# A change to a kernel

A Trainium2 kernel in raw Bass. Each change is traced through the code before it is run; then its result is given, and at the end why.

## The inputs

From the reference program:

~~~python
D_MODEL = 1024
BATCH = 1
SEQ = 1024
DEPTH = 1
DEC_BATCH = 8
DEC_SEQ = 1
PAST_LEN = 8192
PAGE_SIZE = 128
POOL_WIDTH = D_MODEL // 2
POOL_WINDOWS = (2, 4, 8, 16)
N_POOL_GROUPS = len(POOL_WINDOWS)
POOL_GROUP_DIM = POOL_WIDTH // N_POOL_GROUPS
POOL_STATE_LEN = max(POOL_WINDOWS) - 1
N_HEADS = 8
QK_NOPE_DIM = 64
QK_ROPE_DIM = 32
QK_HEAD_DIM = QK_NOPE_DIM + QK_ROPE_DIM
V_HEAD_DIM = 64
MLA_WIDTH = N_HEADS * V_HEAD_DIM
Q_LORA_RANK = 384
KV_LORA_RANK = 256
MIX_WIDTH = POOL_WIDTH + MLA_WIDTH
IN_WIDTH = POOL_WIDTH + Q_LORA_RANK + KV_LORA_RANK + QK_ROPE_DIM
D_FF = 2816
CONV_WIDTH = 3
CONV_STATE_LEN = CONV_WIDTH - 1
ROPE_BASE = 10000.0
RMS_EPS = 1e-6
Q_BLOCK = 128
kernel_name = "hymba_pool_mla_convffn_step"
~~~

The reference program's inputs, by name, type and shape:

~~~text
x_prompt: float32 [1, 1024, 1024]
x_sample: float32 [8, 1, 1024]
cache_ckv: float32 [1, 640, 128, 256]
cache_kpe: float32 [1, 640, 128, 32]
state_pool: float32 [1, 8, 15, 512]
state_conv: float32 [1, 8, 2, 2816]
page_table: int32 [8, 64]
g_mix: float32 [1, 1024]
w_in: float32 [1, 1024, 1184]
g_q_a: float32 [1, 384]
w_uq: float32 [1, 384, 768]
g_qn: float32 [1, 80]
g_kv_a: float32 [1, 256]
w_uk: float32 [1, 256, 8, 64]
g_kn: float32 [1, 80]
w_uv: float32 [1, 256, 8, 64]
w_pool: float32 [1, 4, 128, 128]
s_pool: float32 [1, 512]
g_out: float32 [1, 1024]
w_o: float32 [1, 1024, 1024]
g_ffn: float32 [1, 1024]
w_gate: float32 [1, 1024, 2816]
w_up: float32 [1, 1024, 2816]
conv_w: float32 [1, 3, 2816]
conv_b: float32 [1, 2816]
w_down: float32 [1, 2816, 1024]
~~~

## The kernel

This version passes the check below. Parts that the changes do not touch are left out, as marked.

~~~python
from contextlib import ExitStack
import math
import numpy as np
import concourse.bass as bass
from concourse import mybir
F32 = mybir.dt.float32
F32R = mybir.dt.float32r
I32 = mybir.dt.int32
ALU = mybir.AluOpType
ACT = mybir.ActivationFunctionType
AX = mybir.AxisListType
P = 128
D = 1024
DC = D // P
SEQ = 1024
NB = 8
PAST = 8192
PAGE = 128
TOK = SEQ + NB
NT = SEQ // P + 1
PT = NT - 1
PW = D // 2
WINDOWS = (2, 4, 8, 16)
HIST = max(WINDOWS) - 1
NH, DN, DR, DV = 8, 64, 32, 64
DH = DN + DR
HR = DR // 2
# ... lines 28 to 61 left out
    def sem(self, name):
        return SEMAPHORES.alloc(self.nc, f"{self.tag}_{name}")
POST = [(0, 1, 0) for _ in range(NT)]
class Steps:
    def __init__(self, eng, sem, base=None):
        self.eng, self.sem, self.n, self.base = eng, sem, 0, base
# ... lines 68 to 82 left out
def inputs_and_heads(nc, io, keep):
    ORDER = [0, 1, PT, *range(2, PT)]
# ... lines 85 to 91 stand in the diff
        c = Ctx(nc, stack, "in")
        w_more = c.sb("w_raw", [P, 3, INW])
# ... lines 94 to 97 left out
        sample = w_more[0:NB, 0, :]
# ... lines 99 to 133 left out
        keep.counts = c.at("counts", [P, 4, 16], F32, free_raw + 4480)
        averaged, counts_in = keep.averaged, keep.counts_in = c.sem("averaged"), c.sem("counts_in")
# ... lines 136 to 143 left out
        w_hi_done, w_lo_done = c.sem("w_hi_done"), c.sem("w_lo_done")
# ... lines 145 to 148 left out
        hi_done, lo_done = c.sem("hi_done"), c.sem("lo_done")
        u_kept, q_kept, kv_kept = c.sem("u_kept"), c.sem("q_kept"), c.sem("kv_kept")
        projected = c.sem("projected")
# ... lines 152 to 154 left out
        roped = c.sem("roped")
# ... lines 156 to 158 left out
        keep.projected, keep.u_out, keep.kpe_out, keep.state_kept = projected, u_out, kpe_out, state_kept
        keep.u_kept, keep.q_kept, keep.kv_kept, keep.w_kv_in = u_kept, q_kept, kv_kept, w_kv_in
        keep.q_turned, keep.kv_turned, keep.stored_kv = q_turned, kv_turned, stored_kv
        keep.roped, keep.w_lo_done, keep.pages_in = roped, w_lo_done, pages_in
# ... lines 163 to 166 left out
        def _(sp):
            def load_x(i):
                if i >= 2:
                    sp.wait_ge(xn_done, i - 1)
                sp.dma_start(x[:, i % 2, :], x_rows[i]).then_inc(x_in[i % 2], 16)
            load_x(0)
            load_x(1)
            sp.dma_start(keep.ident[:], io["ident"]).then_inc(ident_in, 16)
            for k in range(DC):
# ... lines 176 to 182 stand in the diff
            for t, name in ((keep.w_uk, "w_uk"), (keep.w_uv, "w_uv")):
                sp.dma_start(t[:], io[name][0].rearrange("(c p) h d -> p c (h d)", p=P)).then_inc(w_kv_in, 16)
            sp.dma_start(io["new_pool_sample"][0, :, 0:HIST - 1, :], io["state_pool"][0, :, 1:HIST, :])\
# ... lines 186 to 193 stand in the diff
                    sp.dma_start(keep.counts[:], io["counts"]).then_inc(counts_in, 16)
                if n == 3:
                    sp.wait_ge(u_out, pos[PT] + 1)
                    sp.wait_ge(kpe_out, pos[PT] + 1)
# ... lines 198 to 213 left out
                sp.wait_ge(roped, n + 1)
                sp.dma_start(dst("kpe", DR), keep.kpe[0:rows, i, :]).then_inc(stored_pe, 16)
# ... lines 216 to 222 left out
        def _(act):
# ... lines 224 to 233 left out
            def stats_sample():
                act.wait_ge(s_in, 16)
                guess(NB, x_s, PT).then_inc(s_guessed, 1)
# ... lines 237 to 242 left out
            def hi(n):
                for half in range(2):
                    act.wait_ge(x_turned, 2 * n + half + 1)
                    if n >= 2:
                        act.wait_ge(projected, n - 1)
                    nc.scalar.activation(hT_hi[:, n % 2, 4 * half:4 * half + 4, :],
                                         tr[:, half, :].rearrange("p (c t) -> p c t", t=P),
                                         ACT.Copy).then_inc(hi_done, 1)
            def pool_inputs(n):
# ... lines 252 to 260 left out
                else:
                    nc.scalar.activation(u_nat[0:NB, n % 2, :], sample[:, 0:PW], ACT.Copy).then_inc(u_out, 1)
            def latents(n):
                i = ORDER[n]
                b, rows = (i + 1) % 2, P if i < PT else NB
                if i < PT:
                    act.wait_ge(projected, i + 1)
                    cq, ckv = out[:, b, 1, 0:RQ], out[:, b, 2, 0:RK]
                else:
                    act.wait_ge(s_kept, 1)
                    cq, ckv = sample[:, PW:PW + RQ], sample[:, PW + RQ:PW + RQ + RK]
                if n == NT - 1:
                    pool_inputs(n)
                    heads.keys_hi(act)
                step(nc.scalar.activation(junk[0:rows, 0:RQ], cq, ACT.Square, accum_out=ssl[0:rows, n, 0:1]))
                step(nc.scalar.activation(junk[0:rows, 0:RK], ckv, ACT.Square, accum_out=ssl[0:rows, n, 1:2]))
                step(nc.scalar.activation(lnl[0:rows, n, 0:1], ssl[0:rows, n, 0:1], ACT.Ln, bias=eps[0:rows], scale=1.0 / RQ))
                step(nc.scalar.activation(lnl[0:rows, n, 1:2], ssl[0:rows, n, 1:2], ACT.Ln, bias=eps[0:rows], scale=1.0 / RK))
                nc.scalar.activation(gl[0:rows, n, :], lnl[0:rows, n, :], ACT.Exp, scale=-0.5).then_inc(gl_done, 1)
                if n < NT - 1:
                    pool_inputs(n)
            def kept(n):
                kept_u(n)
                kept_latents(n)
            def kept_u(n):
                i, bu = ORDER[n], POST[n][0]
                act.wait_ge(u_turned, n + 1)
                if n == 0:
                    act.wait_ge(w_lo_done, DC)
                    act.wait_ge(s_projected, 1)
                if i < PT:
                    nc.scalar.activation(keep.uT[:, :, HIST + i * P:HIST + (i + 1) * P],
                                         tr[:, bu, :].rearrange("p (g t) -> p g t", t=P), ACT.Copy).then_inc(u_kept, 1)
                else:
                    nc.scalar.activation(keep.usT[:, :, :, HIST],
                                         tr[:, bu, :].rearrange("p (g t) -> p g t", t=P)[:, :, 0:NB],
                                         ACT.Copy).then_inc(u_kept, 1)
            def kept_latents(n):
                i, bq, bk = ORDER[n], POST[n][1], POST[n][2]
                cols = slice(i * P, (i + 1) * P)
                act.wait_ge(q_turned, n + 1)
                nc.scalar.activation(keep.cqT[:, :, cols], tr[:, bq, 0:RQ].rearrange("p (g t) -> p g t", t=P),
                                     ACT.Copy).then_inc(q_kept, 1)
                act.wait_ge(kv_turned, n + 1)
                nc.scalar.activation(keep.ckvT[:, :, cols], tr[:, bk, 0:RK].rearrange("p (g t) -> p g t", t=P),
                                     ACT.Copy).then_inc(kv_kept, 1)
            def keep_state():
                act.wait_ge(state_turned, 1)
                nc.scalar.activation(keep.usT[:, :, :, 0:HIST],
                                     tr[:, 1, :].rearrange("p (g n) -> p g n", n=P)[:, :, 0:NB * HIST]
                                     .rearrange("p g (b r) -> p g b r", r=HIST), ACT.Copy).then_inc(state_kept, 1)
# ... lines 312 to 326 stand in the diff
            hi(2)
            latents(0)
            stats(3)
            latents(1)
            kept(0)
            for i in range(2, PT):
                if i == 3:
                    kept(pos[PT])
                if i + 1 < PT:
# ... lines 336 to 346 stand in the diff
            heads.scalar(act, lambda: kept_u(NT - 1), lambda: kept_latents(NT - 1))
        @block.tensor
        def _(pe):
            pe.wait_ge(ident_in, 16)
            def x_unit(n, half):
                if half == 0:
                    pe.wait_ge(xn_done, n + 1)
                free(half)
                for j in range(4):
                    k = 4 * half + j
                    last = nc.tensor.transpose(tr[:, half, j * P:(j + 1) * P], xn[:, n % 2, k * P:(k + 1) * P],
                                               keep.ident[:])
                last.then_inc(x_turned, 1)
                user[half] = (lo_done, 2 * n + half + 1)
            user = [None, None]
            def free(bank):
                if user[bank]:
                    pe.wait_ge(*user[bank])
# ... lines 365 to 384 left out
            def post_unit(n, which):
                bank = POST[n][which]
# ... lines 387 to 391 left out
                free(bank)
                for j in range(m):
                    last = nc.tensor.transpose(tr[:, bank, j * P:(j + 1) * P], src[:, j * P:(j + 1) * P],
                                               keep.ident[:])
                last.then_inc(turned, 1)
# ... lines 397 to 406 stand in the diff
                if k == DC - 1:
                    last.then_inc(projected, 1)
            def turn_state():
                pe.wait_ge(state_in, 16)
                free(1)
                for g in range(4):
                    last = nc.tensor.transpose(tr[:, 1, g * P:g * P + NB * HIST], state[:, g * P:(g + 1) * P],
# ... lines 414 to 433 stand in the diff
                for k in range(DC):
                    part(i, k)
                    if i <= 3:
                        if k < 3:
                            post_unit((pos[0], pos[PT])[i - 2], k)
                        elif k < 5:
                            x_unit(i + 1, k - 3)
                        else:
                            post_unit(pos[i - 1], k - 5)
# ... lines 443 to 454 left out
        def _(dve):
# ... lines 456 to 465 left out
            def norm_sample():
                at = slice(PT, NT)
                dve.wait_ge(s_guessed, 1)
                step(nc.vector.tensor_scalar(tx[0:NB, at], ssx[0:NB, at], 1.0 / D, EPS, ALU.mult, ALU.add))
                step(newton_rsqrt(nc.vector, step, rx[0:NB, at], tx[0:NB, at], gx[0:NB, at], lnx[0:NB, at]))
                nc.vector.tensor_scalar(x_s, x_s, rx[0:NB, at], None, ALU.mult).then_inc(s_normed, 1)
            def scale_sample():
                dve.wait_ge(s_turned, 1)
                nc.vector.tensor_tensor(sT[:], tr[:, 0, 0:DC * NB].rearrange("p (c t) -> p c t", t=NB),
                                        g_mix[:].unsqueeze(2).to_broadcast([P, DC, NB]), ALU.mult).then_inc(s_scaled, 1)
            def lo(n):
                for half in range(2):
                    dve.wait_ge(hi_done, 2 * n + half + 1)
                    nc.vector.tensor_tensor(hT_lo[:, n % 2, 4 * half:4 * half + 4, :],
                                            tr[:, half, :].rearrange("p (c t) -> p c t", t=P),
                                            hT_hi[:, n % 2, 4 * half:4 * half + 4, :].bitcast(F32),
                                            ALU.subtract).then_inc(lo_done, 1)
            def latents(n):
# ... lines 484 to 509 left out
                if n >= 1:
                    dve.wait_ge(roped, n)
# ... lines 512 to 518 stand in the diff
                dve.wait_ge(w_in[k], 16)
                nc.vector.scalar_tensor_tensor(out=w_lo[:, k, :], in0=w_raw[k], scalar=g_mix[:, k:k + 1],
# ... lines 521 to 533 stand in the diff
            lo(2)
            latents(0)
            norm_x(3)
            latents(1)
            for i in range(2, PT):
                if i + 1 < PT:
                    lo(i + 1)
# ... lines 541 to 547 left out
        def _(pool):
# ... lines 549 to 552 left out
            pool.wait_ge(w_lo_done, 2)
# ... lines 554 to 557 left out
            def rotate(n):
# ... lines 559 to 567 left out
                nc.gpsimd.tensor_tensor(keep.kpe[:, i, HR:DR], rot[:, 2, :], rot[:, 3, :], ALU.add).then_inc(roped, 1)
# ... lines 569 to 616 left out
class Heads:
    HALF = 512
    def __init__(self, nc, io, keep, c, tr, out):
        self.nc, self.io, self.keep, self.T, self.out = nc, io, keep, tr, out
        self.w_uq = c.at("w_uq", [P, RQ // P, NH * DH], F32, keep.base)
        at, piece = keep.heads_at, 4 * DH
# ... lines 623 to 632 left out
        self.w_pool = place("w_pool", [P, 4, P])
        self.s_pool = place("s_pool", [P, 4])
# ... lines 635 to 637 left out
        self.sq_q = place("sq_q", [P, NH * DH])
# ... lines 639 to 642 left out
        at = keep.spare_at
# ... lines 644 to 653 left out
        half = keep.mixT_at + 4 * 4 * TOK
        self.u_hi = [c.at(f"{n}_hi", [P, RK // P, NH * DN], F32R, half + 8 * D * i) for i, n in enumerate(("uk", "uv"))]
        self.u_lo = [c.at(f"{n}_lo", [P, RK // P, NH * DN], F32R, half + 8 * D * i + 4 * D) for i, n in enumerate(("uk", "uv"))]
        self.u_raw = [keep.w_uk, keep.w_uv]
        self.s_raw = keep.latT[:, 1:5, SEQ:SEQ + DH]
        self.s_q, self.s_k = self.s_raw[:, 0:2, :], self.s_raw[:, 2:4, :]
        small = keep.latT[:, 0, SEQ:SEQ + 32]
        self.s_ss, self.s_mean, self.s_log, self.s_guess, self.s_rs = (small[:, 4 * n:4 * n + 4] for n in range(5))
        self.s_score = small[:, 20:22]
# ... lines 663 to 669 stand in the diff
        self.consts, self.w_uq_in = c.sem("consts"), c.sem("w_uq_in")
        self.w_split = c.sem("w_split")
        self.w_halved = c.sem("w_halved")
        self.lat_hi_done, self.lat_lo_done = c.sem("lat_hi_done"), c.sem("lat_lo_done")
        self.projected, self.units, self.unit_out = c.sem("projected"), c.sem("units"), c.sem("unit_out")
        self.squared, self.summed, self.guessed = c.sem("squared"), c.sem("summed"), c.sem("guessed")
        self.q_scaled, self.k_ready, self.rotated = c.sem("q_scaled"), c.sem("k_ready"), c.sem("rotated")
        self.act_step, self.dve_step, self.pool_step = c.sem("act_step"), c.sem("dve_step"), c.sem("pool_step")
        self.gains = c.sem("gains")
# ... lines 679 to 684 stand in the diff
        units = [(0, 0)]
# ... lines 686 to 698 stand in the diff
        nc, io, keep, consts = self.nc, self.io, self.keep, self.consts
        col = lambda ap, a, n: ap[0, a:a + n].rearrange("(p o) -> p o", o=1)
        sp.wait_ge(keep.projected, PT)
        with nc.allow_non_contiguous_dma(reason="gains as columns, a few hundred values"):
            for j, name in enumerate(("g_qn", "g_kn")):
                sp.dma_start(self.g_col[0:DN + HR, j:j + 1], col(io[name], 0, DN + HR)).then_inc(consts, 16)
                sp.dma_start(self.g_col[DN + HR:DH, j:j + 1], col(io[name], DN, HR)).then_inc(consts, 16)
            sp.dma_start(self.s_pool[:], io["s_pool"][0].rearrange("(g p) -> p g", p=P)).then_inc(consts, 16)
        sp.dma_start(self.w_pool[:], io["w_pool"][0].rearrange("g c d -> c g d")).then_inc(consts, 16)
        for j, name in enumerate(("g_qn", "g_kn")):
            sp.dma_start(self.g_row[:, j, 0:DN + HR], row_broadcast(io[name], DN + HR)).then_inc(consts, 16)
        sp.dma_start(keep.causal[:], io["causal"]).then_inc(keep.mask_in, 16)
    def project_first(self, pe, between):
        nc, keep, w_uk, w_uq = self.nc, self.keep, self.keep.w_uk, self.w_uq
        cols, Q, K, G = slice(0, P), self.Q(0), self.K(0), 4 * DH
        for sem in (keep.u_out, keep.kpe_out, keep.q_kept, keep.kv_kept):
# ... lines 715 to 724 left out
        last = self.keys_sample()
        last.then_inc(self.projected, 1)
# ... lines 727 to 731 left out
        nc, keep, cols = self.nc, self.keep, slice(SEQ, SEQ + 32)
# ... lines 733 to 738 left out
        nc, keep, cols = self.nc, self.keep, slice(SEQ, SEQ + 32)
# ... lines 740 to 756 left out
    def project_queries(self, pe, i, k):
# ... lines 758 to 766 left out
        if k == RQ // P - 1:
            last.then_inc(self.projected, 1)
    def latent_product(self, out, i, which):
        nc, cols, h, l = self.nc, slice(i * P, (i + 1) * P), self.lat_hi[i % 2], self.lat_lo
        hi, lo = self.u_hi[which], self.u_lo[which]
# ... lines 772 to 775 left out
    def tensor(self, pe):
        nc, keep, T, number, units = self.nc, self.keep, self.T, self.number, self.units
        dT, w_pool = keep.uT, self.w_pool
        def bank(n):
            if n >= 2:
                pe.wait_ge(self.unit_out, n - 1)
            else:
                for sem in (keep.u_kept, keep.q_kept, keep.kv_kept):
                    pe.wait_ge(sem, NT)
            return T[:, n % 2, :]
        def values(i):
# ... lines 787 to 794 left out
            last.then_inc(units, 1)
        def turn(i, u):
            t = bank(number[i, u])
            src = (self.k_nat if u < 3 else self.q_nat)[:, i % 2]
            if u == 1:
                pe.wait_ge(self.k_ready, i + 1)
            if u == 3:
                pe.wait_ge(self.rotated, i + 1)
            for j in range(4):
# ... lines 804 to 814 stand in the diff
        values(0)
        for i in range(1, PT - 1):
# ... lines 817 to 823 left out
            turn(i - 1, 4)
# ... lines 825 to 831 stand in the diff
            last.then_inc(units, 1)
# ... lines 833 to 854 stand in the diff
    def queries_hi(self, act):
        nc, G = self.nc, 4 * DH
        act.wait_ge(self.w_uq_in, 16)
        for k in range(RQ // P):
            for g in range(2):
                nc.scalar.activation(self.uq_hi[2 * k + g], self.w_uq[:, k, g * G:(g + 1) * G], ACT.Copy)\
                  .then_inc(self.w_halved, 1)
    def latents_hi(self, act, i):
        for sem in (self.keep.q_kept, self.keep.kv_kept):
            act.wait_ge(sem, self.keep.pos[i] + 1)
        if i >= 3:
            act.wait_ge(self.units, self.number[i - 2, 0] + 1)
            act.wait_ge(self.projected, i - 1)
        self.nc.scalar.activation(self.lat_hi[i % 2][:], self.lat[:, :, i * P:(i + 1) * P], ACT.Copy)\
          .then_inc(self.lat_hi_done, 1)
    def scalar(self, act, keep_last_u, keep_last_latents):
        nc, keep, T, number = self.nc, self.keep, self.T, self.number
        sq_q, sq_k, sq_e, kpe_ss, s_pool = self.sq_q, self.sq_k, self.sq_e, self.kpe_ss, self.s_pool
        step = Steps(act, self.act_step)
        def squares(i):
            act.wait_ge(self.projected, i + 1)
# ... lines 876 to 881 left out
            act.wait_ge(keep.roped, keep.pos[i] + 1)
            nc.scalar.activation(sq_e[:], keep.kpe[:, i, :], ACT.Square,
                                 accum_out=kpe_ss[:, i:i + 1]).then_inc(self.squared, 1)
        def guesses(i):
            act.wait_ge(self.summed, i + 1)
            if i >= 1:
                act.wait_ge(self.k_ready, i)
            step(nc.scalar.activation(self.log[:], self.mean[:], ACT.Ln))
            nc.scalar.activation(self.guess[:], self.log[:], ACT.Exp, scale=-0.5).then_inc(self.guessed, 1)
        def keep_units(i, us):
            for u in us:
                n = number[i, u]
                act.wait_ge(self.units, n + 1)
                t = T[:, n % 2, :]
                heads = t[0:DH, :].rearrange("p (h t) -> p h t", t=P)
                hs = slice(4 * ((u - 1) % 2), 4 * ((u - 1) % 2) + 4)
                cols = slice(i * P, (i + 1) * P)
                if u == 0:
                    nc.scalar.activation(keep.v[:, i, :], t[:, :], ACT.Copy).then_inc(self.unit_out, 1)
                elif u < 3:
                    nc.scalar.activation(keep.kT[:, hs, cols], heads, ACT.Copy).then_inc(self.unit_out, 1)
                else:
                    if i == 0 and u == 3:
                        act.wait_ge(self.gains, 1)
                    nc.scalar.activation(keep.qT[:, hs, cols], heads, ACT.Copy,
                                         scale=self.gqk_col[:]).then_inc(self.unit_out, 1)
# ... lines 908 to 910 left out
        nc.scalar.activation(self.s_k[:, :, 0:DN], self.S_K().rearrange("p (h d) -> p h d", h=2), ACT.Copy)\
          .then_inc(self.s_copied, 1)
        nc.scalar.activation(self.u_hi[1][:], self.u_raw[1][:], ACT.Copy).then_inc(self.w_halved, 1)
# ... lines 914 to 931 stand in the diff
            nc.scalar.activation(self.s_sq, self.s_raw, ACT.Square).then_inc(self.s_squared, 1)
        def guess_sample():
            act.wait_ge(self.s_summed, 1)
            step(nc.scalar.activation(self.s_log, self.s_mean, ACT.Ln))
            nc.scalar.activation(self.s_guess, self.s_log, ACT.Exp, scale=-0.5).then_inc(self.s_guessed, 1)
        for i in range(1, PT - 1):
            squares(i)
            if i == 1:
                nc.scalar.activation(self.s_q, self.S_Q(), ACT.Copy).then_inc(self.s_copied, 1)
                keep_units(0, (0,))
                act.wait_ge(self.averaged, PT)
            keep_units(i, (0,))
            keep_units(i - 1, (1,))
            if i + 2 < PT:
# ... lines 946 to 951 stand in the diff
                guess_sample()
            keep_units(i - 1, (3, 4))
        squares(PT - 1)
# ... lines 955 to 977 stand in the diff
        self.nc.vector.tensor_tensor(self.u_lo[0][:], self.u_raw[0][:], self.u_hi[0][:].bitcast(F32), ALU.subtract)\
# ... lines 979 to 993 left out
    def vector(self, dve):
        nc, keep = self.nc, self.keep
        sq_q, sq_k, kpe_ss, ss, mean, log, guess, rs = (self.sq_q, self.sq_k, self.kpe_ss, self.ss, self.mean, self.log,
                                                        self.guess, self.rs)
        g_row, q_nat, k_nat, s_sum = self.g_row, self.q_nat, self.k_nat, self.s_sum
        step = Steps(dve, self.dve_step)
        def rows():
            dve.wait_ge(keep.pages_in, 16 * 12)
            nc.vector.tensor_scalar(keep.index[:], keep.pages[:], float(PAGE // 8), keep.sub_row[:], ALU.mult, ALU.add)
            step(nc.vector.tensor_copy(g_row[:, :, DN + HR:DH], g_row[:, :, DN:DN + HR]))
            step(nc.vector.scalar_tensor_tensor(out=g_row[:, 0, :], in0=g_row[:, 0, :], scalar=SCALE,
                                                in1=g_row[:, 1, :], op0=ALU.mult, op1=ALU.mult))
# ... lines 1006 to 1020 left out
        def scale_heads(i):
# ... lines 1022 to 1025 left out
            if i >= 2:
                dve.wait_ge(self.units, self.number[i - 2, 4] + 1)
# ... lines 1028 to 1033 left out
            if i == 1:
                dve.wait_ge(keep.roped, NT)
# ... lines 1036 to 1039 left out
            nc.vector.tensor_tensor(k_nat[:, b, :, DN:DH], keep.kpe[:, i:i + 1, :].to_broadcast([P, NH, DR]),
                                    rk.to_broadcast([P, NH, DR]), ALU.mult).then_inc(self.k_ready, 1)
# ... lines 1042 to 1045 left out
            last.then_inc(self.q_scaled, 1)
        def sample_windows():
            dve.wait_ge(keep.state_kept, 1)
            dve.wait_ge(keep.u_kept, NT)
            for g, w in enumerate(WINDOWS):
                last = nc.vector.tensor_reduce(s_sum[:, g, :], keep.usT[:, g, :, HIST + 1 - w:HIST + 1], AX.X, ALU.add)
            step(last)
            for g, w in enumerate(WINDOWS):
# ... lines 1054 to 1108 stand in the diff
        def rotate(i):
            pool.wait_ge(self.q_scaled, i + 1)
            a, b_ = q_nat[:, i % 2, :, DN:DN + HR], q_nat[:, i % 2, :, DN + HR:DH]
            cos = keep.cos[:, i:i + 1, :].to_broadcast([P, NH, HR])
            sin = keep.sin[:, i:i + 1, :].to_broadcast([P, NH, HR])
# ... lines 1114 to 1120 left out
        def rotate_sample():
            pool.wait_ge(self.s_scaled, 1)
            a, b_, rot = self.s_q[:, :, DN:DN + HR], self.s_q[:, :, DN + HR:DH], self.s_rot
            cos, sin = (t[:, PT:PT + 1, :].to_broadcast([P, 2, HR]) for t in (keep.cos, keep.sin))
# ... lines 1125 to 1127 left out
            step(nc.gpsimd.tensor_tensor(rot[:, 3], a, sin, ALU.mult))
            nc.gpsimd.tensor_tensor(a, rot[:, 0], rot[:, 1], ALU.subtract)
# ... lines 1130 to 1137 stand in the diff
        c = Ctx(nc, stack, "at")
        causal = keep.causal
# ... lines 1140 to 1144 left out
        S = c.ps("S", [P, 4 * 512])
        T = c.ps("T", [P, 2, 512])
# ... lines 1147 to 1149 left out
        turned, kept = c.sem("turned"), c.sem("kept")
# ... lines 1151 to 1163 left out
        start, before, holder, at = [], [], [-1] * 4, 0
# ... lines 1165 to 1178 left out
        units, first_unit, end_unit, normed_at, number = [], [], [], [], {}
# ... lines 1180 to 1463 left out
        at = bass.IndirectOffsetOnAxis(ap=keep.index[:, b * CHUNKS + n:b * CHUNKS + n + 1], axis=0)
# ... lines 1465 to 1467 left out
def cache_and_merge(nc, io, keep):
    START, PACE = 36, 7
    with ExitStack() as stack:
        c = Ctx(nc, stack, "ca")
        slot_in = keep.slot_in
        lat, kpe = keep.lat, keep.kpe_ring
# ... lines 1474 to 1485 left out
        hi = c.at("hi", [P, 2, 2, 2, P], F32R, split)
        lo = c.at("lo", [P, 2, 2, 2, P], F32R, split + 4 * D)
# ... lines 1488 to 1523 left out
        spare = kpe_sq[:].rearrange("p k d -> p (k d)")
# ... lines 1525 to 1534 left out
        KS = banks[:, 0:4, :].rearrange("p (t a) n -> p t a n", a=2)
        KK, SQ = KS[:, :, 0, :], KS[:, :, 1, :]
        TT, KP, CT = banks[:, 4:6, :], banks[:, 6, :], banks[:, 7, :]
        topT, spread = CT[0:NH, RK:RK + P], CT[:, RK + P:RK + P + NH]
        OUT, T = KS, TT
# ... lines 1540 to 1547 left out
        turned, hi_done, lo_done = c.sem("turned"), c.sem("hi_done"), c.sem("lo_done")
        keyed, squared, summed, scored = c.sem("keyed"), c.sem("squared"), c.sem("summed"), c.sem("scored")
        averaged, guessed, maxed, reduced = c.sem("averaged"), c.sem("guessed"), c.sem("maxed"), c.sem("reduced")
# ... lines 1551 to 1589 left out
        keep.half_done, keep.h_lo_done, keep.x1_half, keep.x1_stored = half_done, h_lo_done, x1_half, stored
        keep.tiles_stored = [16 * len(range(n, NT, XS)) for n in range(XS)]
# ... lines 1592 to 1595 left out
        def _(sp):
            def load_m(i):
                sp.dma_start(m[i % 3][:], keep.mixed_dram[:, :, i * P:(i + 1) * P]).then_inc(m_in[i % 3], 16)
            def load_x(i):
                sp.dma_start(x[i % XS][:], x_rows[i]).then_inc(x_in[i % XS], 16)
# ... lines 1601 to 1669 left out
        def sequences(eng, body, last=None):
# ... lines 1671 to 1950 left out
        def _(act):
# ... lines 1952 to 1980 left out
            def split_w_o(j):
# ... lines 1982 to 1985 left out
                nc.scalar.activation(w_o_hi[:, k, g * 512:(g + 1) * 512], w_raw[g][:], ACT.Copy,
                                     scale=keep.g_out[:, k:k + 1]).then_inc(w_o_hi_done, 1)
# ... lines 1988 to 2327 left out
class GateAndUp:
    def __init__(self, nc, io, keep, c):
        self.nc, self.io, self.keep = nc, io, keep
        at, newc_size = keep.after_uv, (4 * FC * (2 + NB) + 31) // 32 * 32
        self.free = at + newc_size + 4 * FC * TOK
        keep.newc = c.at("newc", [P, FC, 2 + NB], F32, at)
        keep.gT = c.at("gT", [P, FC, TOK], F32, at + newc_size)
# ... lines 2335 to 2348 left out
        self.rows = keep.gT[0:20, FC - 3:FC, :].rearrange("p c t -> p (c t)")[:, 0:FF]
        self.G, self.U = keep.banks[:, 5:8, 0:F3], keep.banks[:, 0:3, 0:F3]
        self.T = keep.banks[:, 3, 0:FC * 20].rearrange("p (f n) -> p f n", f=FC)
        self.raw_in = [c.sem("gate_in"), c.sem("up_in")]
        self.hi_done = [c.sem("gate_hi"), c.sem("up_hi")]
        self.lo_done = [c.sem("gate_lo"), c.sem("up_lo")]
        self.ready = [c.sem("gate_ready"), c.sem("up_ready")]
        self.rows_in, self.turned, self.kept, self.padded = (c.sem("rows_in"), c.sem("taps_turned"), c.sem("taps_kept"),
                                                             c.sem("padded"))
# ... lines 2358 to 2360 left out
        keep.down_in = [c.sem(f"down_in{n}") for n in range(2)]
        keep.mlp = self
# ... lines 2363 to 2371 left out
        io, keep, rows = self.io, self.keep, self.rows
# ... lines 2373 to 2384 left out
        nc, keep, GU = self.nc, self.keep, (self.G, self.U)
# ... lines 2386 to 2417 left out
    def hi(self, act, kind, n_in):
        act.wait_ge(self.raw_in[kind], n_in)
        self.nc.scalar.activation(self.w_hi[kind], self.raw[kind], ACT.Copy).then_inc(self.hi_done[kind], 1)
    def scalar(self, act, before_last_exp):
        nc, keep = self.nc, self.keep
# ... lines 2423 to 2425 left out
        for sem, n in zip(keep.x1_stored, keep.tiles_stored):
# ... lines 2427 to 2443 left out
    def lo(self, dve, kind, f):
        dve.wait_ge(self.hi_done[kind], f + 1)
        self.nc.vector.tensor_tensor(self.w_lo[kind], self.raw[kind], self.w_hi[kind].bitcast(F32),
                                     ALU.subtract).then_inc(self.lo_done[kind], 1)
    def vector(self, dve, first_lo, second_w_lo):
        nc, keep = self.nc, self.keep
# ... lines 2450 to 2453 left out
        for sem, n in zip(keep.x1_stored, keep.tiles_stored):
# ... lines 2455 to 2516 left out
class Down:
# ... lines 2518 to 2528 left out
        self.nc, self.io, self.keep = nc, io, keep
# ... lines 2530 to 2547 left out
        self.T = [banks[:, a, :] for a in (0, 1)]
# ... lines 2549 to 2554 left out
        self.w_hi_done, self.w_lo_done, self.g_hi_done, self.g_lo_done = (
            c.sem("down_hi_done"), c.sem("down_lo_done"), c.sem("g_hi_done"), c.sem("g_lo_done"))
# ... lines 2557 to 2584 left out
    def gpsimd(self, pool):
        io, keep, y, y_s, RUNS = self.io, self.keep, self.y, self.y_s, self.RUNS
        self.tokens_lo(pool)
        def load_x(q):
            if q == 0:
                pool.wait_ge(self.new_kept, len(self.NEW))
                pool.dma_start(io["new_conv_prompt"][0, 0], self.new_rows[0:2, :]).then_inc(self.new_stored, 16)
                pool.dma_start(io["new_conv_sample"][0, :, 1, :], self.new_rows[2:2 + NB, :]).then_inc(self.new_stored, 16)
                pool.wait_ge(self.new_stored, 32)
            a, z = RUNS[q]
            for t in range(z - a):
                if q >= 1:
                    pool.wait_ge(self.stored[t], 16 * q)
                pool.dma_start(y[:, t, :], keep.x_dram[a + t]).then_inc(self.x_in[t], 16)
            if q == self.DECODE:
                pool.wait_ge(self.y_s_set, 1)
                for n in range(self.QUARTERS):
                    rows, cols = self.quarter(n)
                    pool.dma_start(y_s[rows, :], keep.x_dram[PT, 0:NB, cols]).then_inc(self.x_s_in, 16)
# ... lines 2604 to 2625 left out
        nc, keep, mlp, RUNS, GROUP = self.nc, self.keep, self.keep.mlp, self.RUNS, self.GROUP
# ... lines 2627 to 2679 left out
        nc, keep = self.nc, self.keep
# ... lines 2681 to 2690 left out
    def hi(self, act, m):
        nc, keep = self.nc, self.keep
        (q, f), b = self.chunks[m], m % 2
        a, z = self.RUNS[q]
        self.landed(act, m)
        if m < 2:
            act.wait_ge(keep.mlp.ready[m], FC)
        else:
            act.wait_ge(self.used, m - 1)
        nc.scalar.activation(self.w_hi[b], self.raw[m % self.RING], ACT.Copy).then_inc(self.w_hi_done, 1)
        nc.scalar.activation(self.g_hi[b][:, 0:(z - a) * P], keep.gT[:, f, a * P:z * P], ACT.Copy)\
          .then_inc(self.g_hi_done, 1)
    def tokens_lo(self, pool):
        nc, keep, wide = self.nc, self.keep, slice(0, self.TILE3 * P)
# ... lines 2705 to 2716 left out
    def lo(self, dve, m):
        nc, keep = self.nc, self.keep
        (q, f), b = self.chunks[m], m % 2
        a, z = self.RUNS[q]
        dve.wait_ge(self.w_hi_done, m + 1)
        nc.vector.tensor_tensor(self.w_lo[b], self.raw[m % self.RING], self.w_hi[b].bitcast(F32),
                                ALU.subtract).then_inc(self.w_lo_done, 1)
        if m == 2:
            return
        dve.wait_ge(self.g_hi_done, m + 1)
        if m == 3:
            dve.wait_ge(self.g_lo_done, 3)
        nc.vector.tensor_tensor(self.g_lo[b][:, 0:(z - a) * P], keep.gT[:, f, a * P:z * P],
                                self.g_hi[b][:, 0:(z - a) * P].bitcast(F32), ALU.subtract).then_inc(self.g_lo_done, 1)
    def vector(self, dve):
        nc, y, y_s = self.nc, self.y, self.y_s
        def add(q):
            a, z = self.RUNS[q]
            for t in range(z - a):
                if z == PT:
                    dve.wait_ge(self.x_in[t], 16 * (q + 1))
                    for h in range(2):
# ... lines 2739 to 2742 left out
                        half = y[:, t, h * 512:(h + 1) * 512]
# ... lines 2744 to 2773 left out
        keep = Keep()
        SEMAPHORES.taken = []
        keep.slot_in = [nc.alloc_semaphore(f"keep_slot_in{n}") for n in range(2 * CHUNKS)]
        keep.mixed_stored = nc.alloc_semaphore("keep_mixed_stored")
        keep.mixed_dram = nc.dram_tensor("mixed_scratch", (P, MIX // P, TOK), F32, kind="Internal").ap()
        keep.w_dram = nc.dram_tensor("mirror_scratch", (NB, NH * DN), F32, kind="Internal").ap()
        keep.coef_dram = nc.dram_tensor("coef_scratch", (NB, NH), F32, kind="Internal").ap()
        keep.q_dram = nc.dram_tensor("rotary_scratch", (NB, NH * DR), F32, kind="Internal").ap()
        keep.x_dram = nc.dram_tensor("x_scratch", (NT, P, D), F32, kind="Internal").ap()
        keep.ident = c.sb("ident", [P, P])
        keep.ones = c.sb("ones", [P, P])
        keep.sub_row = c.sb("sub_row", [P, 1])
        keep.fold = c.sb("fold", [P, NH])
        keep.own = c.sb("own", [NB, NB, NH])
        keep.g_out = c.sb("g_out", [P, DC])
        keep.total = c.sb("total", [P, NB, NH])
        keep.ctx = c.sb("ctx", [P, NB, RK])
        keep.q_s = keep.ctx[0:NB].rearrange("p b c -> p (b c)")[:, NH * DH:2 * NH * DH].rearrange("p (h d) -> p h d", h=NH)
        rows = keep.ctx[0:NB].rearrange("p b c -> p (b c)")
        keep.v_row = rows[:, 0:NH * DN].rearrange("p (h d) -> p h d", h=NH)
        keep.mirror = rows[:, NH * DN:NH * DN + 11 * NH].rearrange("p (n h) -> p n h", h=NH)
        keep.scratch = rows[:, NH * DN + 11 * NH:NH * DN + 11 * NH + 2 * NB * NH]
        keep.w_row = rows[:, 2 * NH * DH:2 * NH * DH + NH * DN].rearrange("p (h d) -> p h d", h=NH)
        keep.w_uv = c.sb("w_uv", [P, RK // P, NH * DV])
        keep.w_mirror = keep.w_uv[:, 1, :]
        keep.after_uv = nc.sbuf_base
# ... lines 2800 to 2864 left out
def constants():
    pos = np.zeros((NT, P), np.float32)
# ... lines 2867 to 2898 left out
~~~

## The check

Each version is built for the chip and then run in the instruction-level simulator with its race detector on. The run must end, and the outputs must be finite and agree with the reference within bounds. A version can fail by a data race, a semaphore race, a deadlock, NaN or inf, wrong values, a read of memory that it has not written, or a refusal by the build. The simulator fills memory that was never written with NaN and refuses most reads of bytes that still belong to an earlier tile. The race detector takes semaphore waits and drains, with what follows from them, as order. Queue order serves between TensorE's matmuls and transposes, except in the row-tile case below; on another engine it does not order a compute instruction's write after an earlier compute instruction's read, whatever the distance. It also counts as data races, when nothing orders them, two engines on one PSUM bank and 32-partition quadrant, reads included; two matmuls from different row tiles of one tiling mode into one bank and quadrant; and two Pool instructions in which different Q7 cores both read or both write the same 16 partitions, the cores being counted from each operand's start partition. A wait on an engine's compute instruction covers its earlier compute instructions. Most reads of SBUF or PSUM bytes last written under another tensor's name are refused, padding included.

## Change 1, to the kernel above

~~~diff
--- before.py
+++ after.py
@@ -85,7 +85,7 @@
     LAG = 3
     STATE_AT = 4
     GROUPS, GW = 4, INW // 4
-    SAMPLE_AT, SAMPLE_PARTS = 2, {3: (0, 1), 4: (2, 3), 5: (4, 5), 6: (6, 7)}
+    SAMPLE_AT, SAMPLE_PARTS = 4, {5: (0, 1, 2, 3), 6: (4, 5, 6, 7)}
     pos = keep.pos = {i: n for n, i in enumerate(ORDER)}
     group = lambda g: (slice(32 * g, 32 * g + NB), slice(g * GW, (g + 1) * GW))
     with ExitStack() as stack:
@@ -176,7 +176,7 @@
                 sp.dma_start(w_raw[k], io["w_in"][0, k * P:(k + 1) * P, :]).then_inc(w_in[k], 16)
                 if k == 0:
                     sp.dma_start(x_s, io["x_sample"].rearrange("b s d -> (b s) d")).then_inc(s_in, 16)
-                if k == 3:
+                if k == 4:
                     load_x(2)
             load_x(3)
             sp.dma_start(state, io["state_pool"][0].rearrange("b r c -> (b r) c")).then_inc(state_in, 16)
@@ -186,8 +186,8 @@
               .then_inc(copied, 16)
             sp.dma_start(io["new_conv_sample"][0, :, 0, :], io["state_conv"][0, :, 1, :]).then_inc(copied, 16)
             for n, i in enumerate(ORDER):
-                if n >= 2 and n + 2 < PT:
-                    load_x(n + 2)
+                if n >= 1 and n + 3 < PT:
+                    load_x(n + 3)
                 if n == 2:
                     sp.wait_ge(w_lo_done, DC)
                     sp.wait_ge(s_projected, 1)
@@ -312,15 +312,15 @@
             act.wait_ge(eps_set, 1)
             stats(0)
             stats(1)
-            hi(0)
             act.wait_ge(gain_in, 16)
             for k in range(DC):
                 act.wait_ge(w_in[k], 16)
                 nc.scalar.activation(w_hi[:, k, :], w_raw[k], ACT.Copy, scale=g_mix[:, k:k + 1]).then_inc(w_hi_done, 1)
                 if k == 0:
+                    hi(0)
+                if k == 3:
+                    stats_sample()
                     hi(1)
-                if k == 1:
-                    stats_sample()
                 if k == 4:
                     stats(2)
             keep_sample()
@@ -336,11 +336,14 @@
                     hi(i + 1)
                 if i + 2 < PT:
                     stats(i + 2)
-                kept(pos[i - 1])
+                if i == 2:
+                    kept_u(pos[i - 1])
+                    latents(pos[PT])
+                    kept_latents(pos[i - 1])
+                else:
+                    kept(pos[i - 1])
                 if i == STATE_AT:
                     keep_state()
-                if i == 2:
-                    latents(pos[PT])
                 if i == PT - 1:
                     heads.latents_hi(act, 1)
                 latents(pos[i])
@@ -397,10 +400,12 @@
                 user[bank] = (kept_sem, n + 1)
             def part(n, k):
                 b = (n + 1) % 2
-                if n <= 1:
-                    pe.wait_ge(w_lo_done, k + 1)
-                pe.wait_ge(lo_done, 2 * n + k // 4 + 1)
+                pe.wait_ge(hi_done, 2 * n + k // 4 + 1)
                 for m, (h, w) in enumerate(((hT_hi, w_hi), (hT_hi, w_lo), (hT_lo, w_hi))):
+                    if n <= 1 and m < 2:
+                        pe.wait_ge((w_hi_done, w_lo_done)[m], k + 1)
+                    if m == 2:
+                        pe.wait_ge(lo_done, 2 * n + k // 4 + 1)
                     for g, (lo, hi) in enumerate(((0, PW), (PW, PW + RQ), (PW + RQ, INW))):
                         last = nc.tensor.matmul(out[:, b, g, 0:hi - lo], h[:, n % 2, k, :], w[:, k, lo:hi],
                                                 start=(k == 0 and m == 0), stop=(k == DC - 1 and m == 2))
@@ -414,20 +419,22 @@
                                                keep.ident[0:NB * HIST, 0:NB * HIST])
                 last.then_inc(state_turned, 1)
                 user[1] = (state_kept, 1)
-            for n in range(2):
-                for half in range(2):
-                    x_unit(n, half)
+            for half in range(2):
+                x_unit(0, half)
             for k in range(DC + LAG):
                 if k < DC:
                     part(0, k)
+                if k == 1:
+                    for half in range(2):
+                        x_unit(1, half)
                 if k >= LAG:
                     part(1, k - LAG)
                 if k == SAMPLE_AT:
                     turn_sample()
                 for m in SAMPLE_PARTS.get(k, ()):
                     sample_part(m)
-                if k in (DC - 1, DC):
-                    x_unit(2, k - DC + 1)
+                if k in (DC - 2, DC - 1):
+                    x_unit(2, k - DC + 2)
             for i in range(2, PT):
                 pe.wait_ge(kpe_out, pos[i - 2] + 1)
                 pe.wait_ge(u_out, pos[i - 2] + 1)
@@ -512,7 +519,6 @@
                 nc.vector.tensor_copy(kpe_raw[rows], k_pe).then_inc(kpe_out, 1)
             norm_x(0)
             norm_x(1)
-            lo(0)
             dve.wait_ge(gain_in, 16)
             for k in range(DC):
                 dve.wait_ge(w_hi_done, k + 1)
@@ -521,13 +527,14 @@
                                                in1=w_hi[:, k, :].bitcast(F32), op0=ALU.mult,
                                                op1=ALU.subtract).then_inc(w_lo_done, 1)
                 if k == 0:
+                    lo(0)
+                if k == 3:
+                    norm_sample()
                     lo(1)
-                if k == 1:
-                    norm_sample()
-                if k == 3:
-                    scale_sample()
                 if k == 4:
                     norm_x(2)
+                if k == 5:
+                    scale_sample()
             dve.wait_ge(s_projected, 1)
             nc.vector.memset(keep.uT[:, :, 0:HIST], 0.0).then_inc(edge_set, 1)
             dve.wait_ge(const_in, 16 * 4)
@@ -663,7 +670,7 @@
         spare = keep.mixT[:, 3, :]
         self.s_sq = spare[:, 0:4 * DH].rearrange("p (n d) -> p n d", n=4)
         self.s_rot = spare[:, 4 * DH:4 * DH + 8 * HR].rearrange("p (n h d) -> p n h d", n=4, h=2)
-        self.s_prod = spare[:, 4 * DH + 8 * HR:6 * DH + 8 * HR].rearrange("p (h d) -> p h d", h=2)
+        self.s_prod = self.sq_q[:, 0:2 * DH].rearrange("p (h d) -> p h d", h=2)
         spare, q_size = keep.ctx[:].rearrange("p b c -> p (b c)"), 2 * NH * DH
         self.q_nat = spare[:, 0:q_size].rearrange("p (n h d) -> p n h d", n=2, h=NH)
         self.rot = spare[:, q_size:q_size + 4 * NH * HR].rearrange("p (n h d) -> p n h d", n=4, h=NH)
@@ -679,6 +686,7 @@
         self.s_copied, self.s_kpe, self.s_squared, self.s_summed, self.s_guessed, self.s_scaled = (
             c.sem(f"s_{n}") for n in ("copied", "kpe_spread", "squared", "summed", "head_guess", "head_scaled"))
         self.s_rotated, self.s_multiplied = c.sem("s_rotated"), c.sem("s_multiplied")
+        self.pooled, self.pooled_out = c.sem("pooled"), c.sem("pooled_out")
         self.averaged, self.sample_d = keep.averaged, c.sem("sample_d")
         self.NCONST = 8
         keep.mask_in = c.sem("mask_in")
@@ -686,13 +694,14 @@
         for i in range(1, PT - 1):
             units += [(i, 0)] + [(i - 1, u) for u in (1, 2, 3, 4)]
         a, b = PT - 2, PT - 1
-        units += [(b, 0), (a, 1), ("y", 0, 0), (a, 2), ("y", 0, 1), (a, 3), ("y", 1, 0), (a, 4), ("y", 0, 2), ("y", 1, 1)]
-        units += [(b, 1), ("y", 2, 0), (b, 2), ("y", 2, 1), ("y", 3, 0), (b, 3), (b, 4), ("y", 3, 1)]
+        units += [(b, 0)] + [(a, u) for u in (1, 2, 3, 4)] + ["sample"] + [(b, u) for u in (1, 2, 3, 4)]
         self.number = {unit: n for n, unit in enumerate(units)}
     def Q(self, i):
         return self.out[:, (i + 1) % 2, 1:3, :]
     def K(self, i):
         return self.out[:, (i + 1) % 2, 0, :]
+    def Y(self, n):
+        return self.out[:, 1, n % 3, :]
     def load_queries(self, sp):
         sp.dma_start(self.w_uq[:], self.io["w_uq"][0].rearrange("(c p) n -> p c n", p=P)).then_inc(self.w_uq_in, 16)
     def sync(self, sp):
@@ -804,11 +813,16 @@
                 last = nc.tensor.transpose(t[0:DH, j * P:(j + 1) * P], src[:, 4 * ((u - 1) % 2) + j, :],
                                            keep.ident[:])
             last.then_inc(units, 1)
-        def pooled(g, j):
-            pe.wait_ge(self.averaged, PT)
-            nc.tensor.matmul(bank(number["y", g, j])[:, 0:self.HALF], w_pool[:, g, :],
-                             dT[:, g, HIST + j * self.HALF:HIST + (j + 1) * self.HALF],
-                             start=True, stop=True).then_inc(units, 1)
+        def pooled(n):
+            g, j = divmod(n, 2)
+            if n == 0:
+                pe.wait_ge(self.averaged, PT)
+                pe.wait_ge(self.k_ready, PT - 1)
+                pe.wait_ge(self.q_scaled, PT - 1)
+            if n >= 3:
+                pe.wait_ge(self.pooled_out, n - 2)
+            nc.tensor.matmul(self.Y(n), w_pool[:, g, :], dT[:, g, HIST + j * self.HALF:HIST + (j + 1) * self.HALF],
+                             start=True, stop=True).then_inc(self.pooled, 1)
         self.project_keys(pe, 1)
         for k in range(RQ // P):
             self.project_queries(pe, 1, k)
@@ -825,7 +839,7 @@
             self.project_queries(pe, i + 1, 2)
         def pooled_sample():
             pe.wait_ge(self.sample_d, 1)
-            t = bank(number["y", 0, 2])
+            t = bank(number["sample"])
             for g in range(4):
                 last = nc.tensor.matmul(t[:, g * NB:(g + 1) * NB], w_pool[:, g, :], self.s_sum[:, g, :], start=True,
                                         stop=True)
@@ -833,22 +847,22 @@
         values(PT - 1)
         pe.wait_ge(self.consts, 16 * self.NCONST)
         turn(PT - 2, 1)
-        pooled(0, 0)
+        pooled(0)
         turn(PT - 2, 2)
-        pooled(0, 1)
+        pooled(1)
         turn(PT - 2, 3)
-        pooled(1, 0)
+        pooled(2)
         turn(PT - 2, 4)
         pooled_sample()
-        pooled(1, 1)
+        pooled(3)
         turn(PT - 1, 1)
-        pooled(2, 0)
+        pooled(4)
         turn(PT - 1, 2)
-        pooled(2, 1)
-        pooled(3, 0)
+        pooled(5)
+        pooled(6)
         turn(PT - 1, 3)
         turn(PT - 1, 4)
-        pooled(3, 1)
+        pooled(7)
     def keys_hi(self, act):
         act.wait_ge(self.keep.w_kv_in, 32)
         self.nc.scalar.activation(self.u_hi[0][:], self.u_raw[0][:], ACT.Copy).then_inc(self.w_halved, 1)
@@ -914,18 +928,25 @@
         keep_last_latents()
         self.latents_hi(act, 2)
         guesses(0)
-        def keep_pooled(g, j):
-            n = number["y", g, j]
-            act.wait_ge(self.units, n + 1)
-            nc.scalar.activation(keep.mixT[:, g, j * self.HALF:(j + 1) * self.HALF], T[:, n % 2, 0:self.HALF], ACT.Copy,
-                                 scale=s_pool[:, g:g + 1]).then_inc(self.unit_out, 1)
+        def keep_pooled(n):
+            g, j = divmod(n, 2)
+            act.wait_ge(self.pooled, n + 1)
+            nc.scalar.activation(keep.mixT[:, g, j * self.HALF:(j + 1) * self.HALF], self.Y(n), ACT.Copy,
+                                 scale=s_pool[:, g:g + 1]).then_inc(self.pooled_out, 1)
         def keep_pooled_sample():
-            n = number["y", 0, 2]
+            n = number["sample"]
             act.wait_ge(self.units, n + 1)
             for g in range(4):
                 last = nc.scalar.activation(keep.mixT[:, g, SEQ:TOK], T[:, n % 2, g * NB:(g + 1) * NB], ACT.Copy,
                                             scale=s_pool[:, g:g + 1])
             last.then_inc(self.unit_out, 1)
+        def spread_sample():
+            act.wait_ge(self.projected, 2)
+            act.wait_ge(keep.roped, keep.pos[PT] + 1)
+            for g in range(4):
+                last = nc.scalar.activation(self.s_k[32 * g:32 * g + 32, :, DN:DH],
+                                            keep.kpe[0:32, PT:PT + 1, :].to_broadcast([32, 2, DR]), ACT.Copy)
+            last.then_inc(self.s_kpe, 1)
         def square_sample():
             act.wait_ge(self.s_copied, 2)
             act.wait_ge(self.s_kpe, 1)
@@ -946,6 +967,8 @@
                 self.latents_hi(act, i + 2)
             guesses(i)
             keep_units(i - 1, (2,))
+            if i == 2:
+                spread_sample()
             if i == 3:
                 square_sample()
             if i == 4:
@@ -955,23 +978,18 @@
         keep_units(PT - 1, (0,))
         keep_units(PT - 2, (1,))
         act.wait_ge(self.consts, 16 * self.NCONST)
-        keep_pooled(0, 0)
+        keep_pooled(0)
         guesses(PT - 1)
         keep_units(PT - 2, (2,))
-        keep_pooled(0, 1)
+        keep_pooled(1)
         keep_units(PT - 2, (3,))
-        keep_pooled(1, 0)
+        keep_pooled(2)
         keep_units(PT - 2, (4,))
         keep_pooled_sample()
-        keep_pooled(1, 1)
+        keep_pooled(3)
         keep_units(PT - 1, (1,))
-        keep_pooled(2, 0)
-        keep_units(PT - 1, (2,))
-        keep_pooled(2, 1)
-        act.wait_ge(self.s_multiplied, 1)
-        keep_pooled(3, 0)
-        keep_units(PT - 1, (3, 4))
-        keep_pooled(3, 1)
+        keep_pooled(4)
+        keep_units(PT - 1, (2, 3, 4))
     def keys_lo(self, dve):
         self.latents_lo(dve, 1)
         dve.wait_ge(self.w_halved, 1)
@@ -1054,55 +1072,53 @@
                 last = nc.vector.scalar_tensor_tensor(out=s_sum[:, g, :], in0=s_sum[:, g, :], scalar=1.0 / w,
                                                       in1=keep.usT[:, g, :, HIST], op0=ALU.mult, op1=ALU.subtract)
             last.then_inc(self.sample_d, 1)
-        def spread_sample():
-            dve.wait_ge(self.projected, 2)
-            dve.wait_ge(keep.roped, keep.pos[PT] + 1)
-            for g in range(4):
-                last = nc.vector.tensor_copy(self.s_k[32 * g:32 * g + 32, :, DN:DH],
-                                             keep.kpe[0:32, PT:PT + 1, :].to_broadcast([32, 2, DR]))
-            last.then_inc(self.s_kpe, 1)
         def sum_sample():
             dve.wait_ge(self.s_squared, 1)
             step(nc.vector.tensor_reduce(self.s_ss, self.s_sq, AX.X, ALU.add))
             nc.vector.tensor_scalar(self.s_mean, self.s_ss, 1.0 / DH, EPS, ALU.mult, ALU.add).then_inc(self.s_summed, 1)
-        def scale_sample():
+        def root_sample():
             dve.wait_ge(self.s_guessed, 1)
             step(newton_rsqrt(nc.vector, step, self.s_rs, self.s_mean, self.s_guess, self.s_log))
+        def scale_sample():
             nc.vector.tensor_tensor(self.s_raw, self.s_raw, self.s_rs.unsqueeze(2).to_broadcast([P, 4, DH]), ALU.mult)\
               .then_inc(self.s_scaled, 1)
         def score_sample():
             dve.wait_ge(self.s_rotated, 1)
             step(nc.vector.tensor_tensor(self.s_q, self.s_q, g_row[:, 0:1, :].to_broadcast([P, 2, DH]), ALU.mult))
             step(nc.vector.tensor_tensor(self.s_prod, self.s_q, self.s_k, ALU.mult))
-            step(nc.vector.tensor_reduce(self.s_score, self.s_prod, AX.X, ALU.add))
-            for g in range(4):
-                last = nc.vector.tensor_copy(keep.s_own[:, 2 * g:2 * g + 2], self.s_score[32 * g:32 * g + NB])
-            last.then_inc(self.s_multiplied, 1)
+            nc.vector.tensor_reduce(self.s_score, self.s_prod, AX.X, ALU.add).then_inc(self.s_multiplied, 1)
+        def keep_pooled(n):
+            g, j = divmod(n, 2)
+            dve.wait_ge(self.pooled, n + 1)
+            nc.vector.tensor_scalar(keep.mixT[:, g, j * self.HALF:(j + 1) * self.HALF], self.Y(n),
+                                    self.s_pool[:, g:g + 1], None, ALU.mult)
         self.queries_lo(dve)
         for i in range(PT):
             sums(i)
             if i == 0:
                 values_lo()
+            if i == 5:
+                root_sample()
             scale_heads(i)
             if i + 2 < PT:
                 self.latents_lo(dve, i + 2)
             if i == 0:
                 columns()
-            if i == 1:
-                spread_sample()
             if i == 2:
                 sample_windows()
             if i == 3:
-                rows()
                 sum_sample()
-            if i == 4:
+            if i == 5:
                 scale_sample()
-            if i == 5:
-                score_sample()
+        rows()
+        score_sample()
+        keep_pooled(5)
+        keep_pooled(6)
         dve.wait_ge(self.rotated, PT)
         dve.wait_ge(self.units, self.number[PT - 1, 4] + 1)
         for g in range(4):
             nc.vector.tensor_copy(keep.q_s[:, 2 * g:2 * g + 2, :], self.s_q[32 * g:32 * g + NB])
+        keep_pooled(7)
     def gpsimd(self, pool):
         nc, keep, q_nat, rot = self.nc, self.keep, self.q_nat, self.rot
         step = Steps(pool, self.pool_step)
@@ -1130,8 +1146,11 @@
             nc.gpsimd.tensor_tensor(b_, rot[:, 2], rot[:, 3], ALU.add).then_inc(self.s_rotated, 1)
         for i in range(PT):
             rotate(i)
-            if i == 4:
+            if i == 5:
                 rotate_sample()
+        pool.wait_ge(self.s_multiplied, 1)
+        for g in range(4):
+            nc.gpsimd.tensor_copy(keep.s_own[:, 2 * g:2 * g + 2], self.s_score[32 * g:32 * g + NB])
 BIG, NONE, SIGN, SQUARE, LOG, GUESS, NORM, ARM, STEP, BETA, COEF = range(11)
 def attend_prompt(nc, io, keep):
     with ExitStack() as stack:
~~~

### Trace

1. Diff, in order.
- Constants: SAMPLE_AT 2→4; SAMPLE_PARTS packed into k=5, 6.
- SP: `load_x(2)` moves to k==4; loads 4..7 are issued one n earlier (x, x_in, xn_done).
- ACT: `hi(0)` after w_hi 0; `stats_sample` and `hi(1)` after w_hi 3. At i==2 `latents(pos[PT])` moves between `kept_u` and `kept_latents`.
- PE: `part` waits on hi_done, w_hi_done, w_lo_done and lo_done separately; `x_unit(1,·)` at k==1; `x_unit(2,·)` at k=6, 7.
- DVE: lo(0), lo(1), norm_sample and scale_sample move.
- Heads: `s_prod` moves into sq_q; new semaphores pooled and pooled_out; pooled products move from T to `Y(n)=out[:,1,n%3,:]`; a single "sample" unit remains.
- spread_sample moves DVE→ACT; root_sample is split from scale_sample; rows and score_sample move after the loop; DVE keeps 5, 6, 7.
- s_own copies move DVE→Pool; rotate_sample goes to i==5.

2. Can the new start deadlock? PE: x_unit(0,0..1), then part(0,0) needs hi_done 1, w_hi_done 1, w_lo_done 1, lo_done 1. ACT gives w_hi 0 then hi(0); DVE gives w_lo 0 then lo(0). part(0,1) needs w counts of 2, issued before any wait on x_turned 3. x_unit(1,0) needs lo_done 1, x_unit(1,1) lo_done 2: both from lo(0). ACT hi(1) then sees x_turned 3 and 4. part(1,0) at k=3 needs hi_done 3 and lo_done 3, from lo(1) after w_lo 3. No cycle.

3. Sample path. turn_sample follows part(0,4) and part(1,1). Its operand comes from norm_sample at DVE k==3, itself fed by stats_sample at ACT k==3. scale_sample follows w_lo 5 and needs turn_sample only. The sample parts come at k=5 and 6, after it. The body of `sample_part` is left out; parts 6 and 7 stood at k==6 already, so its own wait position there is unaltered. x_unit(2,0) needs xn_done 3 from norm_x(2) at DVE k==4, fed by load_x(2), which waits only xn_done 1.

4. Do the split waits in `part` drop an order? The hT_lo product (m==2) still waits `lo_done, 2*n + k//4 + 1`. hT_hi waits hi_done of the same half. hi(n) waits `projected, n - 1`, so hT_hi[n%2] is free, and lo(n) follows hi_done. For n≥2 the weight counts were reached at part(0,7) on the same PE queue.

5. Loads: n=1..4 give 4..7. load_x(4) needs xn_done 3; load_x(5) xn_done 4 (norm_x(3), after latents(0)); load_x(6) xn_done 5; load_x(7) at n=4 xn_done 6. SP has by then issued the stores of earlier n. Lines 541-547 are left out, but no printed wait closes a loop.

6. ACT at i==2: kept_u(1) frees bank 0 for the kv unit of n=1; latents(2) waits s_kept, long met; kept_latents(1) then waits q_turned 2 and kv_turned 2. PE reaches those without latents(2) being later.

7. Y banks. Q(6) and K(6) are out[:,1,...]. pooled(0) waits k_ready 7 and q_scaled 7, which cover DVE's reads of i=6; sums(6) followed ACT's squares(6). Reuse: pooled(3..7) wait pooled_out 1..5, and ACT's keeps 0..4 supply exactly 5. Y(5)=bank 2 and Y(6)=bank 0 are kept by DVE while ACT is at Y(4)=bank 1; distinct banks. Y(7) overwrites bank 1 after pooled_out 5. Each output is 512 fp32, one bank.

8. Unit order: PE gives (7,0),(6,1..4),sample,(7,1..4), and ACT keeps them in that order. ACT's keep_pooled(0) before guesses(7) needs only DVE i=6, so turn(7,1)'s k_ready 8 is reachable.

9. s_prod in sq_q: ACT last writes sq_q in squares(7). DVE's sums(7) must see that, and scale_heads(7) follows guesses(7), which waits summed 8. So both ACT's write and DVE's own earlier read are closed before score_sample. The name is the same tensor, sq_q.

10. mixT[:,3,0:512] holds s_sq (384) and s_rot (128). keep_pooled(6) writes it on DVE after `dve.wait_ge(self.s_rotated, 1)`; the s_sq read was stepped. s_pool on DVE has no printed wait, but PE waits consts 16*8 before pooled(0), and DVE waits pooled. Both are ordered.

11. spread_sample on ACT at i==2 keeps its two waits, and s_kpe is met before square_sample at i==3. root_sample at i==5 needs guess_sample at ACT i==4. Pool rotate_sample after rotate(5) needs scale_sample at DVE i=5, which needs nothing from rotate(6). No cycle. rows() is later; its index reader is left out.

12. s_own copies on Pool. Operands: input s_score[32g:32g+8], output keep.s_own on partitions 0-7. Counted from each operand's start, Q7 core 0 does all of it. For g=1 core 0 reads partitions 32-39, group 32-47. The preceding Pool work is rotate(7), 128 partitions starting at 0, where core 2 reads 32-47. Is it finished? The only printed wait between is `pool.wait_ge(self.s_multiplied, 1)`.

13. s_multiplied comes from DVE's score_sample, whose only Pool-side wait is s_rotated 1, signalled after rotate(5). rotate(6) and rotate(7) follow that on Pool. DVE's `dve.wait_ge(self.rotated, PT)` stands after score_sample and the two keeps, so it does not precede s_multiplied. rotate(7) starts at q_scaled 8 and DVE goes straight on to rows and score_sample. Lines 1114-1120 are partly hidden; the final rotation instruction signals `rotated`, which no printed Pool line waits for.

14. The Trainium skill's GPSIMD engine reference says consecutive Pool instructions are not a barrier between Q7 cores: a core starts its next share while others still work. The check counts two unordered Pool instructions whose different cores read the same 16 partitions as a data race. rotate(7)'s tail (core 2 on 32-47) and the g=1 copy (core 0 on 32-47) fit in cores and partitions; so do g=2 with core 4 and g=3 with core 6. The four copies among themselves all use core 0 and are clean.

15. Weighing: the waits of the input phase, the Y bank rotation and sq_q all close as far as they are printed. The one open pair is Pool's rotate(7) tail against the s_own copies, since s_multiplied orders only work up to rotate_sample. The forecast is a data race there, with doubt left by the hidden end of rotate.

Verdict before the run: it fails with a data race (chance of passing: 36 in 100).

### Result

The version failed with a data race.

~~~text
RaceCondition: Serialization hazard (Pool instruction with Q7 core 0 reading SBUF partitions 32-47 then Pool instruction with Q7 core 2 reading SBUF partitions 32-47): the earlier instruction is Pool instruction #209 and engine Pool is only synchronized with Pool instructions through #207 when the current instruction issues; two Q7 cores both reading, or both writing, the same 16 SBUF partitions at the same time can corrupt data and hang the Pool engine (seen on trn2 hardware). Make the Pool engine wait for the earlier instruction's completion before it issues the current one.
Earlier instruction:
I-3194 :  PL TensorCopy out=[dt.float32@attn_s_own_set+2:[[8, 8], [1, 2]]] in=[dt.float32@mid_latT_set+185364:[[5760, 8], [1, 2]]] 
Current instruction:
I-3242 :  PL DMACopy out=[dt.float32@cache_kpe_3219_set:[[3072, 128], [1, 256]]] in=[dt.float32@in_cache_kpe_set:[[256, 10240], [1, 256]], dt.int32@attn_index_set:[[64, 128], [1, 1]], R[Pool_last_index_3240]] queue=qPoolDynamic mode=Copy oob_is_err=True cce_op=AluOpType.bypass single_packet=False ant_dge_precooked=False  update:S[keep_slot_in0]+=16
~~~

## Trying a fix

The message pairs Pool #209, a copy of `s_score` into `keep.s_own` columns 2-3, so g=1, with the first indirect DMA reading `attn_index`. The copy starts at partition 32, so core 0 reads 32-47; the DMA reads the index from partition 0, so core 2 reads them. Pool is synchronised only through #207. Change 1 moved the four copies to Pool with no increment and no wait after them. Steps 12 to 14 looked at rotate(7) before the copies; the run names the DMA after them. A repair must make Pool wait for its copies, and one wait on the fourth covers all, whatever later Pool instruction comes. The printed lines also order the copies only after rotate(5), so `rotated` at `PT` is awaited before them.

~~~diff
--- before.py
+++ after.py
@@ -1150,6 +1150,8 @@
                 rotate_sample()
         pool.wait_ge(self.s_multiplied, 1)
+        pool.wait_ge(self.rotated, PT)
         for g in range(4):
-            nc.gpsimd.tensor_copy(keep.s_own[:, 2 * g:2 * g + 2], self.s_score[32 * g:32 * g + NB])
+            last = nc.gpsimd.tensor_copy(keep.s_own[:, 2 * g:2 * g + 2], self.s_score[32 * g:32 * g + NB])
+        step(last)
 BIG, NONE, SIGN, SQUARE, LOG, GUESS, NORM, ARM, STEP, BETA, COEF = range(11)
 def attend_prompt(nc, io, keep):
~~~

`step(last)` increments `pool_step` on the fourth copy and, as its other uses imply, waits for it, so the index DMA issues after all four. `rotated` reaches `PT` by Pool's own earlier rotations, so that wait cannot close a loop. The body of `Steps` is left out, as are the later readers of `keep.s_own` and of the `mixT` parts that DVE now writes; a second fault hidden there is the main risk, though a moderate one. Chance of passing: 75 in 100.

The patched version passed the check.

The run confirms that the reported pair is gone; the patched version was not run on a chip. `step(last)` cures the fault, and change 1 stays whole. The `self.rotated` wait was not tested alone, and no message shows a need for it. "only after rotate(5)" falls short: `s_rotated` covers `rotate_sample` too. That `step` waits was inferred from its uses. Given up are the overlap of the copies with the gather's issue and, unless the left-out lines already close it, that of rotate(7)'s tail with the copies.

## Why change 1 failed

The deciding rule, from the check and the message: in two Pool instructions, two different Q7 cores may not both read, or both write, the same 16 partitions without a completion wait or an explicit drain between. The Trainium skill's GPSIMD reference says consecutive Pool instructions are no barrier between cores, and the message reports this hazard on trn2 hardware, so a chip is exposed too. Before the change the copies ran on DVE, outside the Q7 rule.

The trace in hindsight. The outcome was forecast from a partly wrong cause: right copies, core and partitions, wrong partner. Steps 12 and 14 hold in how they count core 0 on 32-47. Step 15 is false: "The one open pair is Pool's rotate(7) tail against the s_own copies". The trace never followed Pool past the copies. rotate(7)'s tail was not also open: the message has Pool synchronised through #207, and with the g=1 copy as #209 that is the last instruction before the copies. The patched version keeps everything else in change 1, so it bears out the conclusions of steps 2 to 11 that nothing deadlocks or races there, though their arguments rest partly on left-out lines.

To carry over. When work whose operands start at different partitions moves to Pool, count the Q7 cores from each operand's start. Where different cores read, or write, the same 16 partitions, look for a completion wait or an explicit drain on both sides: against the Pool work before it and the Pool instructions after it, an indirect DMA's offset read included.
